# A change to a kernel

A Trainium2 kernel in raw Bass. Each change is traced through the code before it is run; then its result is given, and at the end why.

## The inputs

From the reference program:

~~~python
D_MODEL = 2048
BATCH = 1
SEQ = 256
DEPTH = 2
D_FOURIER = D_MODEL // 2
FOURIER_GROUPS = 8
FOURIER_GROUP_DIM = D_FOURIER // FOURIER_GROUPS
V_HEAD_DIM = 128
D_ATTN = D_MODEL // 2
N_HEADS = D_ATTN // V_HEAD_DIM
QK_NOPE_DIM = 128
QK_ROPE_DIM = 64
QK_HEAD_DIM = QK_NOPE_DIM + QK_ROPE_DIM
Q_LORA_RANK = D_MODEL // 4
KV_LORA_RANK = D_MODEL // 8
D_MIX = D_FOURIER + D_ATTN
IN_SPLITS = (D_FOURIER, D_FOURIER, Q_LORA_RANK, KV_LORA_RANK, QK_ROPE_DIM, D_ATTN)
D_IN = sum(IN_SPLITS)
ROPE_THETA = 10000.0
Q_BLOCK = 128
NORM_EPS = 1e-6
DEEPNORM_ALPHA = (2 * DEPTH) ** 0.25
DEEPNORM_BETA = (8 * DEPTH) ** -0.25
DEPTH_2 = 1
N_META = 16
POOL_WIDTH = D_MODEL // 2
POOL_WINDOWS = (2, 4, 8, 16)
N_POOL_GROUPS = len(POOL_WINDOWS)
POOL_GROUP_DIM = POOL_WIDTH // N_POOL_GROUPS
CONV_WIDTH = D_MODEL // 2
CONV_KERNEL = 31
D_FF = 4 * D_MODEL
IN_COLS = POOL_WIDTH + 2 * CONV_WIDTH + 2 * D_MODEL
RMS_EPS = 1e-6
LN_EPS = 1e-5
_drawn_inputs = setup_inputs
def setup_inputs(seed=0):
    out = dict(first_inputs(seed))
    for name, value in second_inputs(seed + 1).items():
        if name != "x":
            out[name + "_2"] = value
    return out
def setup_inputs(seed=0):
    import zlib
    import numpy as np
    out = dict(_drawn_inputs(seed))
    spreads = {}
    factors = {'b_ada': 6.314,
     'q_norm': 8.0,
     'w_q_b': 3.469,
     'kv_norm': 8.0,
     'b_dw_2': 3.34,
     'conv_ln_b_2': 6.497}
    for name, (base, spread) in spreads.items():
        noise = np.random.default_rng([zlib.crc32(name.encode()), seed]).standard_normal(out[name].shape)
        drawn = base * np.exp(spread * noise) if base else spread * noise
        out[name] = __import__('jax').numpy.asarray(drawn.astype(out[name].dtype))
    for name, factor in factors.items():
        out[name] = (out[name] * factor).astype(out[name].dtype)
    return out
~~~

## The kernel

This version passes the check below. Parts that the changes do not touch are left out, as marked.

~~~python
from contextlib import ExitStack, contextmanager
import numpy as np
import concourse.bass as bass
from concourse import mybir
F32 = mybir.dt.float32
F32R = mybir.dt.float32r
I32 = mybir.dt.int32
ALU = mybir.AluOpType
ACT = mybir.ActivationFunctionType
AX = mybir.AxisListType
P = 128
T = 256
META = 16
TM = T + META
D = 2048
KT = D // P
DEPTH = 2
HEADS = 8
GROUPS = 8
ROPE = 64
QT = 512 // P
CT = 256 // P
# ... lines 23 to 27 left out
ALPHA = (2 * DEPTH) ** 0.25
SM_SCALE = 1.0 / float(np.sqrt(192.0))
CH = 16 * P
HALF = CH // 2
# ... lines 32 to 38 stand in the diff
PER_LAYER = L_OUT + KT
B2_MIX = DEPTH * PER_LAYER
# ... lines 41 to 47 left out
ADA0 = 2 * KT
# ... lines 49 to 55 left out
    COL[_name] = NV
    NV += _n
# ... lines 58 to 63 stand in the diff
    return g % 2 if g >= B2_MIX else (o - (o > L_DFT)) % 2
class Chain:
    def __init__(self, eng, sem):
        self.eng, self.sem, self.n, self.i, self.per = eng, sem, 0, None, 0
    def link(self, ins, lag=0):
        self.n += 1
        ins.then_inc(self.sem, 1)
        n = self.n - lag
        self.eng.wait_ge(self.sem, n if self.i is None else self.i * self.per + n)
    @contextmanager
    def loop(self, start, end, per):
        base = self.n
# ... lines 76 to 80 left out
def build(nc, stream, ada0, ada, vectors, rows, taps, consts, positions, x, meta, out):
    with ExitStack() as ctx:
        def sb(name, cols, dt=F32):
            return ctx.enter_context(nc.sbuf_tensor(name, [P, cols], dt))
        def sem(name):
            return ctx.enter_context(nc.semaphore(name))
# ... lines 87 to 91 left out
        grow = sb("grow", D)
# ... lines 93 to 107 left out
        mod = sb("mod", 2 * DEPTH * KT)
        ones = sb("ones", P)
        csil = sb("csil", 2 * KT)
# ... lines 111 to 113 left out
        row = rs
        taps_w = rope[:, 0:TAPS * CONV]
        mu = grow[:, 0:T]
        ps = ctx.enter_context(nc.psum_tensor("ps", [P, 8 * 512], F32))
        def bank(b, a=0, n=T):
            return ps[:, b * 512 + a:b * 512 + a + n]
# ... lines 120 to 123 left out
        def staged_buf(q):
            return grow[:, q % 2 * 4 * T:(q % 2 + 1) * 4 * T]
        def turn_banks(n, q):
            return (((0, 1), (0, 1)), ((2, 3), (0, 1)), ((2, 3), (4, 5)), ((2, 5), (6, 7)))[n][q % 2]
# ... lines 128 to 134 stand in the diff
            return ((2, 3), (4, 5))[j % 2][t]
        def parts(t):
# ... lines 137 to 145 left out
        def sums(t, j=0, n=4):
# ... lines 147 to 157 left out
        ident, pairs = con[:, 0:P], con[:, P:2 * P]
        ada_ring = area[:, 0:2 * CH]
        ada_acc = area[:, 2 * CH:3 * CH]
# ... lines 161 to 177 left out
        weights_used = sem("weights_used")
        ada0_landed = [sem(f"ada0_landed{i}") for i in range(3)]
        ada0_used = sem("ada0_used")
# ... lines 181 to 188 stand in the diff
        x_in = sem("x_in")
        small = sem("small")
        ones_set, c_tanh, c_ready = sem("ones_set"), sem("c_tanh"), sem("c_ready")
# ... lines 192 to 202 left out
        lat_y, lat_h, lat_l = sem("lat_y"), sem("lat_h"), sem("lat_l")
        cw_ps, cw_h, cw_l = sem("cw_ps"), sem("cw_h"), sem("cw_l")
        kr_rot, kr_sum, kr_h, kr_l = sem("kr_rot"), sem("kr_sum"), sem("kr_h"), sem("kr_l")
# ... lines 206 to 208 left out
        y_mul, y_h, y_l = sem("y_mul"), sem("y_h"), sem("y_l")
        q_h, q_l, qr_rot = sem("q_h"), sem("q_l"), sem("qr_rot")
        v_h, v_l = sem("v_h"), sem("v_l")
# ... lines 212 to 236 left out
        def _(sp):
# ... lines 238 to 245 left out
            def load(g, par, waits):
# ... lines 247 to 255 left out
                sp.dma_start(raw[:, bass.ds((g % RAW) * CH, CH)],
                             stream[bass.ds(g, 1)].rearrange("a p n -> (a p) n")).then_inc(landed[par], 16)
# ... lines 258 to 275 left out
        def _(pool):
            def row(to, r, done):
                pool.dma_start(to, rows[r].partition_broadcast(P)).then_inc(done, 16)
            def weights(a, par):
                pool.dma_start(ada_ring[:, par * CH:(par + 1) * CH],
                               ada[bass.ds(a, 1)].rearrange("a p n -> (a p) n")).then_inc(ada_landed[par], 16)
            pool.wait_ge(ada0_used, ADA0)
            weights(0, 0)
            weights(1, 1)
            pool.wait_ge(ln_lo, 8)
# ... lines 286 to 295 stand in the diff
                weights(3 * KT + par, par)
            pool.wait_ge(ln_lo, 16)
# ... lines 298 to 307 stand in the diff
            pool.wait_ge(cn_l, CONV)
            row(grow[:, :], R_MIX, grow_in)
            pool.wait_ge(wo_out, 8)
            row(grow[:, :], R_MLP, grow_in)
        @block.tensor
        def _(pe):
# ... lines 314 to 317 left out
            def wb(par, k, n=P):
                at = par * CH + k * P
# ... lines 320 to 332 left out
            def chunk(g, par, o, ops):
# ... lines 334 to 336 left out
                blocks(par, o, ops, range(8, 16), False, True).then_inc(weights_used, 1)
# ... lines 338 to 356 left out
            def piece(l, q, j, kk):
                g, k = l * PER_LAYER + 2 * q + j, 4 * q + kk
                if kk % 2 == 0:
                    half(g, kk // 2)
                    pe.wait_ge(ln_lo, 8 * l + k // 2 + 1)
                for m in range(4):
                    at = j * CH + kk * BLK + m * P
                    o = mm3(lat_ps(4 * j + m), (w_hi[:, at:at + P], w_lo[:, at:at + P]), a_ops(k),
                            k == 0 and m % 2 == 0, k == KT - 1, True)
                if kk == 3:
                    o.then_inc(weights_used, 1)
# ... lines 368 to 389 left out
            def token_chunk(g, par, q, banks, ops, tail=False):
# ... lines 391 to 408 left out
                o.then_inc(weights_used, 1)
            def y_tok(k, t):
                at = k * T + t * P
                return y_hi[:, at:at + P], y_lo[:, at:at + P]
# ... lines 413 to 432 stand in the diff
                r, s = divmod(c, 4)
                if r and s == 0:
                    pe.wait_ge(row_in, r)
                pe.wait_ge(ada0_landed[c % 3], 16 * (c // 3 + 1))
                for k in range(4):
                    at = KT + 4 * s + k
# ... lines 439 to 441 left out
            def turn_row(r):
                pe.wait_ge(row_in, r + 1)
# ... lines 444 to 453 left out
            for c in range(ADA0):
# ... lines 455 to 457 left out
                if c == 5:
                    pe.wait_ge(m_sq, 1)
                    pe.matmul(bank(5, 0, META), ones[:, :], zs[:, 0:META], start=True, stop=True)\
# ... lines 461 to 474 stand in the diff
                if l:
# ... lines 476 to 485 left out
                for j, b in enumerate(CW_BANKS):
                    o = mm3(bank(b, 0, 512), wb(0, 8 + j // 2), wb(0, 4 * (j % 2), 512), True, True)
# ... lines 488 to 495 stand in the diff
                pe.wait_ge(lat_acc, 6 * (l + 1))
                pe.wait_ge(cw_l, 4 * l + 4)
                pe.matmul(bank(1, 0, 2 * T), ones[:, :], sc[:, 0:2 * T], start=True, stop=True)\
# ... lines 499 to 504 stand in the diff
                        o = mm3(bank(3, j * T), (u_hi[:, j * P:(j + 1) * P], u_lo[:, j * P:(j + 1) * P]),
                                (cw_hi[:, bass.ds(q * T, T)], cw_lo[:, bass.ds(q * T, T)]), True, True)
                    o.then_inc(t_ps, 1)
                to_tokens(0)
                def seq_dft(q, first):
                    pe.wait_ge(t_l, 8 * l + q + 1)
                    if first:
                        pe.wait_ge(lo_ready, 2 * (G + L_DFT) + 2)
                        pe.wait_ge(z_ready, 16 * l + 1)
                    else:
                        pe.wait_ge(y_mul, 16 * l + q)
                    for j in range(4):
                        tile_, trig = j // 2, j % 2
                        at, rhs = tile_ * T + trig * P, (2 * trig + tile_) * T
                        o = mm3(bank(2), (t_hi[:, at:at + P], t_lo[:, at:at + P]),
                                (dft_hi[:, rhs:rhs + T], dft_lo[:, rhs:rhs + T]), j == 0, j == 3)
                    o.then_inc(yf_ps, 1)
                def group(q, second=False):
# ... lines 523 to 541 stand in the diff
                    par = slot_of(G + L_HEAD)
                    half(g, 0)
                    if first:
                        pe.wait_ge(lat_l, 6 * (l + 1))
                        pe.wait_ge(z_ready, 16 * l + GROUPS)
# ... lines 547 to 551 left out
                    if not first:
                        pe.wait_ge(v_l, 8 * l + h)
# ... lines 554 to 560 left out
                    o.then_inc(weights_used, 1)
# ... lines 562 to 568 left out
                def attend(h, first=False):
                    pe.wait_ge(pt_l, 8 * l + h + 1)
                    pe.wait_ge(v_l, 8 * l + h + 1)
                    if not first:
                        pe.wait_ge(y_mul, 16 * l + GROUPS + h)
# ... lines 574 to 577 left out
                def head(h, first, second=False):
                    g = G + L_HEAD + 2 * h
                    par = slot_of(G + L_HEAD + 1)
                    project(h, first)
                    if first:
                        seq_dft(GROUPS - 1, False)
                    half(g + 1, 0)
                    if first:
                        pe.wait_ge(y_mul, 16 * l + GROUPS)
                    else:
                        pe.wait_ge(z_ready, 16 * l + GROUPS + h)
                    blocks(par, bank(2), a_ops, range(8), True, False)
                    if not first:
                        turn(h - 1)
                    half(g + 1, 1)
                    blocks(par, bank(2), a_ops, range(8, 16), False, True).then_inc(weights_used, 1)
                    pe.wait_ge(q_l, 3 * (8 * l + h) + 3)
                    if first:
                        pe.wait_ge(kr_l, l + 1)
                    for qt in range(2):
                        s = slice(qt * P, (qt + 1) * P)
                        mm3(bank(5, qt * T), (qn_hi[:, s], qn_lo[:, s]), (kn_hi, kn_lo), True, False)
# ... lines 600 to 621 stand in the diff
                        pe.wait_ge(y_l, 16 * l + 12)
                    token_chunk(g + c, slot_of(g + c), q, (out_bank(j, 0), out_bank(j, 1)), y_tok, c == 15)
                    if c == 0:
# ... lines 625 to 632 stand in the diff
                if first and par == 0:
# ... lines 634 to 658 left out
            o.then_inc(weights_used, 1)
# ... lines 660 to 663 left out
            def gate_b(i, b):
                g, g0 = B2_GATE + 4 * i + b, B2_GATE + b
# ... lines 666 to 733 left out
        def _(ac):
            def split(g, par, slot, dft=False, used=None):
                ac.wait_ge(landed[par], 8 * (g - par) + 16)
                if not (isinstance(g, int) and g < 2):
                    ac.wait_ge(weights_used, g - 1 if used is None else used)
                n = HALF // 2 if dft else HALF
                for h in range(2):
                    to = dft_hi[:, h * n:(h + 1) * n] if dft else w_hi[:, slot * CH + h * n:slot * CH + (h + 1) * n]
                    ac.copy(to, raw[:, bass.ds((g % RAW) * CH + h * n, n)]).then_inc(hi_ready, 1)
            def after(g, base):
                split(g + 2, base % 2, slot_of(base + 2))
# ... lines 745 to 791 left out
            for l in range(DEPTH):
                G = l * PER_LAYER
                if l:
                    ac.wait_ge(mod_ready, 3)
# ... lines 796 to 805 left out
                ac.wait_ge(weights_used, G + FIRST)
                ac.copy(u_hi, lat_ps(LAT)).then_inc(u_h, 1)
                def lat_square(m):
                    if m:
                        ac.wait_ge(lat_acc, 6 * l + m)
                    ac.activation(sc[:, 2 * T:3 * T], lat_ps(m), ACT.Square).then_inc(lat_sq, 1)
                def cw(j):
                    b, trig, g4 = CW_BANKS[j], j // 2, j % 2
                    ac.wait_ge(cw_ps, 4 * l + j + 1)
# ... lines 815 to 831 stand in the diff
                    ac.copy(y_hi[:, bass.ds(t * T, T)], sc[:, 2 * T:3 * T]).then_inc(y_h, 1)
                def group(q, first):
                    g, g0 = G + L_FOUR + 2 * q, G + L_FOUR + 2
                    if not first:
                        ac.wait_ge(weights_used, g + 1)
# ... lines 837 to 843 stand in the diff
                    ac.copy(t_hi, bank(3, 0, 2 * T)).then_inc(t_h, 1)
                group(0, True)
                with ac.Fori(1, GROUPS // 2 + 1) as q:
                    group(q, False)
                def latents(tiles_):
                    for m in tiles_:
                        ac.wait_ge(lat_y, 6 * l + m + 1)
                        ac.copy(lat_hi[:, m * T:(m + 1) * T], sc[:, (m % 2) * T:(m % 2 + 1) * T]).then_inc(lat_h, 1)
# ... lines 852 to 857 left out
                ac.copy(kr_hi, bank(4)).then_inc(kr_h, 1)
                y_part(GROUPS - 1)
                def turned(h):
                    ac.wait_ge(pt_ps, 8 * l + h + 1)
                    ac.copy(pt_hi, bank(3, 0, 2 * T)).then_inc(pt_h, 1)
                def head(h, first):
                    g, g0 = G + L_HEAD + 2 * h, G + L_HEAD
                    ac.wait_ge(weights_used, g + 1)
                    ac.copy(qn_hi, bank(0)).then_inc(q_h, 1)
                    ac.copy(kn_hi, bank(1)).then_inc(q_h, 1)
                    ac.wait_ge(qr_rot, 8 * l + h + 1)
                    ac.copy(qr_hi, sc[:, 3 * T:4 * T]).then_inc(q_h, 1)
                    after(g, g0)
                    if not first:
                        turned(h - 1)
                    ac.wait_ge(weights_used, g + 2)
                    if not first:
                        ac.wait_ge(z_ready, 16 * l + GROUPS + h)
                    ac.activation(th[:, 0:T], bank(2), ACT.Tanh, scale=0.5).then_inc(z_tanh, 1)
                    if not first:
                        ac.wait_ge(o_ps, 8 * l + h)
                    ac.wait_ge(q_l, 3 * (8 * l + h) + 2)
                    ac.copy(vv_hi, bank(1, T)).then_inc(v_h, 1)
                    after(g + 1, g0 + 1)
                    if not first:
                        y_part(GROUPS + h - 1)
                    ac.wait_ge(s_max, 8 * l + h + 1)
                    for qt in range(2):
                        ac.activation(sc[:, qt * T:(qt + 1) * T], bank(5, qt * T), ACT.Exp,
                                      bias=stat[:, 2 + qt:3 + qt], scale=SM_SCALE,
                                      accum_out=stat[:, 4 + qt:5 + qt]).then_inc(s_exp, 1)
                    ac.wait_ge(s_sum, 8 * l + h + 1)
                    for qt in range(2):
                        s = sc[:, qt * T:(qt + 1) * T]
                        ac.mul(s, s, stat[:, 6 + qt:7 + qt]).then_inc(p_ready, 1)
# ... lines 893 to 906 stand in the diff
                    root("post0b", 1, 1e-6)
# ... lines 908 to 923 left out
            def mix_tile(j, par, first):
                g, p0 = B2_MIX + MIX * j, B2_MIX + par
                ac.wait_ge(weights_used, g + 1)
                after(g, p0)
                ac.wait_ge(weights_used, g + 2)
                ac.activation(th[:, :], bank(1, 0, TM), ACT.Tanh, scale=0.5).then_inc(cv_tanh, 1)
                after(g + 1, p0 + 1)
                ac.wait_ge(weights_used, g + 3)
                if not first:
                    ac.wait_ge(pl_sum, j)
                ac.copy(pool_z, bank(2, 0, TM)).then_inc(pl_in, 1)
# ... lines 935 to 963 left out
            def gate_b(i, b, first=False):
                g, g0 = B2_GATE + 4 * i + b, B2_GATE + b
# ... lines 966 to 970 left out
            def branches(i, b):
                g, g0 = B2_GATE + 4 * i + 2 + b, B2_GATE + b
# ... lines 973 to 1076 left out
        def _(ve):
            own = Chain(ve, dve)
            def split(g, slot, dft=False, halves=range(2)):
                n = HALF // 2 if dft else HALF
                for h in halves:
                    ve.wait_ge(hi_ready, 2 * g + h + 1)
                    if dft:
                        to, hi = dft_lo[:, h * n:(h + 1) * n], dft_hi[:, h * n:(h + 1) * n]
                    else:
                        s = slice(slot * CH + h * n, slot * CH + (h + 1) * n)
                        to, hi = w_lo[:, s], w_hi[:, s]
                    ve.tensor_tensor(to, raw[:, bass.ds((g % RAW) * CH + h * n, n)], hi.bitcast(F32),
                                     ALU.subtract).then_inc(lo_ready, 1)
            def after(g, base):
                split(g + 2, slot_of(base + 2))
            def sub_hi(out_, exact, hi):
                return ve.tensor_tensor(out_, exact, hi.bitcast(F32), ALU.subtract)
            def over_tokens(t, k):
# ... lines 1095 to 1129 stand in the diff
                own.link(ve.reciprocal(part, part))
            def aggregate(name, t):
                ve.bn_aggr(ln[:, 48 + 2 * t:50 + 2 * t], parts(t)).then_inc(tok_var, 1)
                ve.wait_ge(tok_var, TOK[name] + 1)
            def total(name, t):
                ve.tensor_reduce(var(t), sums(t), AX.X, ALU.add).then_inc(tok_var, 1)
# ... lines 1136 to 1232 left out
            for q in range(4):
# ... lines 1234 to 1237 left out
                split(2 * q + 1, 1)
# ... lines 1239 to 1248 stand in the diff
                ve.tensor_tensor(sc[:, 3 * T:4 * T], lat_ps(LAT - 1), rope[:, :], ALU.mult).then_inc(kr_rot, 1)
                def lat_add(m):
                    ve.wait_ge(lat_sq, 6 * l + m + 1)
                    acc = sc[:, 0:T] if m < QT else sc[:, T:2 * T]
                    if m:
                        ve.wait_ge(lat_acc, 6 * l + m)
                    if m in (0, QT):
                        ve.tensor_copy(acc, sc[:, 2 * T:3 * T]).then_inc(lat_acc, 1)
                    else:
                        ve.tensor_tensor(acc, acc, sc[:, 2 * T:3 * T], ALU.add).then_inc(lat_acc, 1)
                def cw(j):
                    b, trig, g4 = CW_BANKS[j], j // 2, j % 2
                    to, hi = (t[:, g4 * 4 * T:(g4 + 1) * 4 * T].rearrange("p (g c) -> p g c", g=4)
# ... lines 1262 to 1278 stand in the diff
                    o(ve.tensor_scalar(part, whole, 1.0 / count, 1e-6, ALU.mult, ALU.add))
                def latents(tiles_):
# ... lines 1281 to 1283 left out
                    for m in (*tiles_, None):
                        if m is not None:
# ... lines 1286 to 1289 left out
                            ve.scalar_tensor_tensor(out=sc[:, (m % 2) * T:(m % 2 + 1) * T], in0=lat_ps(m),
                                                    scalar=gain, in1=row_, op0=ALU.mult, op1=ALU.mult)\
                                .then_inc(lat_y, 1)
# ... lines 1293 to 1298 left out
                def y_tile(t, o):
                    ve.scalar_tensor_tensor(out=sc[:, 2 * T:3 * T], in0=o, scalar=0.5, in1=zs[:, :],
                                            op0=ALU.mult, op1=ALU.mult).then_inc(y_mul, 1)
                def y_rest(t):
                    ve.wait_ge(y_h, 16 * l + t + 1)
                    sub_hi(y_lo[:, bass.ds(t * T, T)], sc[:, 2 * T:3 * T], y_hi[:, bass.ds(t * T, T)])\
                        .then_inc(y_l, 1)
                def gate(t, b):
# ... lines 1307 to 1336 stand in the diff
                group(GROUPS // 2, False)
# ... lines 1338 to 1346 stand in the diff
                ve.wait_ge(z_ready, 16 * l + GROUPS)
                y_tile(GROUPS - 1, bank(2))
                y_rest(GROUPS - 1)
                def turned(h):
# ... lines 1351 to 1357 stand in the diff
                    sub_hi(qn_lo, bank(0), qn_hi).then_inc(q_l, 1)
                    ve.wait_ge(q_h, 3 * (8 * l + h) + 2)
                    sub_hi(kn_lo, bank(1), kn_hi).then_inc(q_l, 1)
# ... lines 1361 to 1367 stand in the diff
                    split(g + 2, slot_of(g0), halves=(1,))
                    if not first:
                        ve.wait_ge(o_ps, 8 * l + h)
                        ve.wait_ge(z_ready, 16 * l + GROUPS + h)
                        y_tile(GROUPS + h - 1, bank(4))
                        ve.wait_ge(y_mul, 16 * l + GROUPS + h)
                    gate(GROUPS + h, 2)
                    ve.wait_ge(v_h, 8 * l + h + 1)
                    sub_hi(vv_lo, bank(1, T), vv_hi).then_inc(v_l, 1)
                    after(g + 1, g0 + 1)
                    if not first:
                        y_rest(GROUPS + h - 1)
                    ve.wait_ge(s_ps, 8 * l + h + 1)
                    own.link(ve.tensor_reduce(stat[:, 0:2], bank(5, 0, 2 * T).rearrange("p (q k) -> p q k", q=2),
                                              AX.X, ALU.max))
# ... lines 1383 to 1396 stand in the diff
                        ve.wait_ge(weights_used, G + L_OUT + 4 * j + 4)
                    else:
                        ve.wait_ge(first_tok, TOK0[f"out{l}"] + j + 1)
                    tmp = sc[:, t * BLK:(t + 1) * BLK]
# ... lines 1401 to 1411 left out
                def shifted(t, j):
                    return ve.scalar_tensor_tensor(out=xt(t, j), in0=xt(t, j), scalar=rstd_(t),
                                                   in1=lnb[:, j * BLK:(j + 1) * BLK], op0=ALU.mult, op1=ALU.add)
                g = G + L_OUT
                turned(HEADS - 1)
# ... lines 1417 to 1432 stand in the diff
                        z_block(c // 4 - 1, 1)
# ... lines 1434 to 1440 left out
                if l == 0:
# ... lines 1442 to 1449 left out
                    ve.sem_inc(aff_done, 1)
                    invert("pre1", 0)
                    invert("pre1b", 1)
# ... lines 1453 to 1459 stand in the diff
                        if q < 2:
# ... lines 1461 to 1465 left out
                else:
# ... lines 1467 to 1480 left out
                    for q in range(4):
                        split_scaled(2, 2 * q, "g_pre_mix")
                        split_scaled(2, 2 * q + 1, "g_pre_mix")
# ... lines 1484 to 1490 stand in the diff
                for k in range(lo, hi):
# ... lines 1492 to 1511 left out
            for j in range(CONV):
# ... lines 1513 to 1517 left out
                ve.scalar_tensor_tensor(out=pad[:, ahead:ahead + TM], in0=th[:, :], scalar=1.0, in1=bank(0, 0, TM),
                                        op0=ALU.add, op1=ALU.mult).then_inc(cv_in, 1)
# ... lines 1520 to 1579 left out
            def branches(i, b):
                g, g0 = B2_GATE + 4 * i + 2 + b, B2_GATE + b
# ... lines 1582 to 1637 left out
            def up(f, i, b):
# ... lines 1639 to 1645 left out
                at = bass.ds((2 * i + b) * T, T)
# ... lines 1647 to 1695 left out
            for t in range(2):
# ... lines 1697 to 1702 left out
                for j in range(4):
                    ve.scalar_tensor_tensor(out=xt(t, j), in0=wide[:, t * D + j * BLK:t * D + (j + 1) * BLK],
                                            scalar=rstd_(t), in1=xt(t, j), op0=ALU.mult, op1=ALU.add).then_inc(y_out, 1)
def by_tile(w):
    k, n = w.shape
    return w.reshape(k // P, P, n // P, P).transpose(2, 1, 0, 3).reshape(n // P, P, k)
# ... lines 1709 to 1711 left out
def padded(chunks):
    out = np.zeros((chunks.shape[0], P, CH), np.float32)
    out[:, :, :chunks.shape[2]] = chunks
    return out
# ... lines 1716 to 1723 left out
def weight_stream(i):
    parts = []
    cos_s, sin_s = dft(T)
    cos_c, sin_c = dft(P)
    seq = np.concatenate([t.reshape(2, P, T).transpose(1, 0, 2).reshape(P, 2 * T) for t in (cos_s, -sin_s)], axis=1)
    seq = seq.astype(np.float32)
    chan = np.concatenate([cos_c, sin_c], axis=1).astype(np.float32)
    for l in range(DEPTH):
        w = np.asarray(i["w_in"][l])
        u, z, cq, ckv, kr, za = np.split(w, np.cumsum([1024, 1024, 512, 256, ROPE]), axis=1)
        early = by_block(np.concatenate([cq, ckv, kr, swap_halves(kr), u[:, :P]], axis=1))
# ... lines 1735 to 1742 stand in the diff
        rp = np.concatenate([rp, swap_halves(rp)], axis=-1)
        head = np.concatenate([nope, rp, wkv[:, :, :, 0], wkv[:, :, :, 1]], axis=0)
        head = head.transpose(2, 1, 0, 3).reshape(HEADS, P, 12 * P)
        parts.append(np.stack([padded(head), by_tile(za)], axis=1).reshape(2 * HEADS, P, CH))
# ... lines 1747 to 1760 left out
    parts.append(np.concatenate([up, down.reshape(FF_BLOCKS, KT, P, CH)], axis=1).reshape(-1, P, CH))
    return np.concatenate(parts, axis=0)
# ... lines 1763 to 1801 left out
~~~

## The check

Each version is built for the chip and then run in the instruction-level simulator with its race detector on. The run must end, and the outputs must be finite and agree with the reference within bounds. A version can fail by a data race, a semaphore race, a deadlock, NaN or inf, wrong values, a read of memory that it has not written, or a refusal by the build. The simulator fills memory that was never written with NaN and refuses most reads of bytes that still belong to an earlier tile.

## Change 1, to the kernel above

~~~diff
--- before.py
+++ after.py
@@ -32,7 +32,7 @@
 RAW = 3
 FIRST = 8
 L_FMIX = FIRST
-L_DFT = FIRST + 1
+L_DFT = FIRST + 2
 L_FOUR = FIRST + 1
 L_HEAD = L_FOUR + 2 * GROUPS
 L_OUT = L_HEAD + 2 * HEADS
@@ -58,6 +58,8 @@
 NC_ = 2 * P + 3
 BLK = 512
 CW_BANKS = (0, 2, 3, 1)
+ROW_BANK = {2: 7, 3: 6, 4: 5}
+W_ADDS = ((1, 3, 4, 6, 8, 10, 12), (3, 4, 5, 6, 7, 8, 10, 12))
 R_GATE, R_LNG, R_LNB, R_MIX, R_MLP = 0, DEPTH, 2 * DEPTH, 3 * DEPTH, 3 * DEPTH + 1
 def slot_of(g):
     o = g % PER_LAYER
@@ -128,7 +130,7 @@
         def turned_tile(n, k):
             return bank(turn_banks(n, k // 4)[k % 4 // 2], k % 2 * T)
         def out_bank(j, t):
-            return ((6, 7), (0, 1))[j % 2][t]
+            return ((0, 1), (6, 7))[j % 2][t]
         def wo_bank(j, t):
             return ((6, 7), (3, 4))[j % 2][t]
         def down_bank(j, t):
@@ -181,8 +183,7 @@
         row_in = sem("row_in")
         col_ps, col_in = sem("col_ps"), sem("col_in")
         ada_landed = [sem("ada_landed0"), sem("ada_landed1")]
-        ada_step = sem("ada_step")
-        ada_clear = sem("ada_clear")
+        ada_step, ada_pe, ada_rows = sem("ada_step"), sem("ada_pe"), sem("ada_rows")
         ada_summed = sem("ada_summed")
         mod_ready = sem("mod_ready")
         vec_in = sem("vec_in")
@@ -286,10 +287,10 @@
             row(grow[:, :], R_GATE, grow_in)
             with pool.Fori(1, 3 * KT // 2) as i:
                 for par in range(2):
-                    pool.wait_ge(ada_step, 2 * i + par - 1)
+                    pool.wait_ge((ada_step, ada_pe)[par], i)
                     weights(2 * i + par, par)
             for par, r in enumerate((R_LNG, R_LNB)):
-                pool.wait_ge(ada_step, 3 * KT - 1 + par)
+                pool.wait_ge((ada_step, ada_pe)[par], 3 * KT // 2)
                 row((lng, lnb)[par], r, aff_in)
             pool.wait_ge(aff_done, 1)
             for par in range(2):
@@ -298,10 +299,10 @@
             row(grow[:, :], R_GATE + 1, grow_in)
             with pool.Fori(3 * KT // 2 + 1, 2 * KT) as i:
                 for par in range(2):
-                    pool.wait_ge(ada_step, 2 * i + par - 1)
+                    pool.wait_ge(ada_step, 2 * i + par - 1 - 3 * KT // 2)
                     weights(2 * i + par, par)
             for par, r in enumerate((R_LNG + 1, R_LNB + 1)):
-                pool.wait_ge(ada_step, 4 * KT - 1 + par)
+                pool.wait_ge(ada_step, 5 * KT // 2 - 1 + par)
                 row((lng, lnb)[par], r, aff_in)
             pool.wait_ge(qr_rot, 8 * DEPTH)
             pool.dma_start(taps_w, taps).then_inc(taps_in, 16)
@@ -413,20 +414,39 @@
             def a_tok(k, t):
                 at = k * TM + META + t * P
                 return a_hi[:, at:at + P], a_lo[:, at:at + P]
-            def ada_sum(r):
-                pe.wait_ge(ada_step, KT * (r - 1))
-                if r > 2:
-                    pe.wait_ge(mod_ready, r - 2)
+            def ada_add(n):
+                r = 2 + n // KT
+                pe.wait_ge(ada_landed[1], 16 * (n // 2 + 1))
+                for j in range(4):
+                    o = pe.matmul(ps[32 * j:32 * j + 1, ROW_BANK[r] * 512:(ROW_BANK[r] + 1) * 512],
+                                  csil[:, KT + n % KT:KT + n % KT + 1], ada_ring[:, CH + j * BLK:CH + (j + 1) * BLK],
+                                  start=n % KT == 1, stop=False)
+                o.then_inc(ada_pe, 1)
+            def finish_rows(r):
+                pe.wait_ge(ada_step, KT // 2 * (r - 1))
+                for j in range(4):
+                    o = pe.matmul(ps[32 * j:32 * j + 1, ROW_BANK[r] * 512:(ROW_BANK[r] + 1) * 512],
+                                  ones[:, 0:1], ada_acc[:, j * BLK:(j + 1) * BLK], start=False, stop=True)
+                o.then_inc(ada_rows, 1)
+            def row_part(j, a, n):
+                return row[32 * j:32 * j + 1, a:a + n]
+            def turn_rows(b, taken):
+                pe.wait_ge(row_in, taken)
                 for m in range(KT):
-                    o = pe.matmul(bank(7, m, 1), ada_acc[:, m * P:(m + 1) * P], ones[:, 0:1],
+                    j = m // 4
+                    o = pe.matmul(bank(b, m, 1), row_part(j, m % 4 * P, P), ones[32 * j:32 * j + 1, 0:1],
                                   start=True, stop=True)
                 o.then_inc(ada_summed, 1)
-            def gate_sum(l):
-                r = 3 * l + 2
-                pe.wait_ge(ada_step, KT * (r - 1))
-                pe.wait_ge(lat_y, 6 * (l + 1))
+            def spread_rows(taken):
+                pe.wait_ge(row_in, taken)
+                for j in range(4):
+                    o = pe.matmul(bank(2 + j, 0, BLK), ones[32 * j:32 * j + 1, :], row_part(j, 0, BLK),
+                                  start=True, stop=True)
+                o.then_inc(ada_summed, 1)
+            def gate_sum():
+                pe.wait_ge(ada_step, 5 * KT // 2)
                 for b in range(4):
-                    o = pe.matmul(bank(4 + b, 0, BLK), ones[:, :], ada_acc[:, b * BLK:(b + 1) * BLK],
+                    o = pe.matmul(bank(2 + b, 0, BLK), ones[:, :], ada_acc[:, b * BLK:(b + 1) * BLK],
                                   start=True, stop=True)
                 o.then_inc(ada_summed, 1)
             def ada_chunk(c):
@@ -461,14 +481,15 @@
                         .then_inc(m_acc, 1)
                 if c % 8 == 7:
                     turn_tokens(0, c // 8)
-                if c >= 10:
-                    n = c - 10
+                if c >= 12:
+                    n = c - 12
                     if n == 0:
                         pe.wait_ge(ln_var, NORM["meta"] + 1)
                     piece(0, n // 8, n % 8 // 4, n % 4)
-            piece(0, 2, 1, 2)
+            piece(0, 2, 1, 0)
             turn_row(ADA0 // 4 - 1)
-            piece(0, 2, 1, 3)
+            for kk in range(1, 4):
+                piece(0, 2, 1, kk)
             quarter_of(0, 3)
             for l in range(DEPTH):
                 G = l * PER_LAYER
@@ -488,8 +509,7 @@
                     o.then_inc(cw_ps, 1)
                 pe.wait_ge(cw_ps, 4 * (l + 1))
                 pe.nop().then_inc(weights_used, 1)
-                pe.nop().then_inc(weights_used, 1)
-                g = G + L_FOUR + 1
+                g = G + L_FMIX + 1
                 pe.wait_ge(cw_l, 4 * l + 2)
                 half(g, 0)
                 blocks(slot_of(g), bank(2), a_ops, range(8), True, False)
@@ -499,6 +519,8 @@
                     .then_inc(lat_stat, 1)
                 half(g, 1)
                 blocks(slot_of(g), bank(2), a_ops, range(8, 16), False, True).then_inc(weights_used, 1)
+                pe.wait_ge(weights_used, g + 1)
+                pe.nop().then_inc(weights_used, 1)
                 def to_tokens(q):
                     pe.wait_ge(u_l, 8 * l + q + 1)
                     for j in range(2):
@@ -523,19 +545,29 @@
                     g = G + L_FOUR + 2 * q
                     g0 = slot_of(G + L_FOUR + 2)
                     chunk(g, g0, bank(0), a_ops)
+                    if l == 0 and q == GROUPS - 1:
+                        finish_rows(2)
                     seq_dft(q - 1, second)
                     if second:
                         pe.wait_ge(ln_var, NORM[f"lat{l}"] + 1)
                     pe.wait_ge(z_ready, 16 * l + q)
                     chunk(g + 1, 1 - g0, bank(1), a_ops)
                     to_tokens(q)
-                group(1, True)
-                with pe.Fori(2, GROUPS - 1) as q:
-                    group(q)
-                gate_sum(l)
-                group(GROUPS - 1)
+                if l == 0:
+                    pe.wait_ge(kr_rot, 1)
+                    ada_add(1)
+                    for q in range(1, GROUPS):
+                        group(q, q == 1)
+                        if q < GROUPS - 1:
+                            ada_add(2 * q + 1)
+                        if q == GROUPS - 2:
+                            ada_add(2 * q + 3)
+                    ada_add(KT + 1)
+                else:
+                    group(1, True)
+                    with pe.Fori(2, GROUPS) as q:
+                        group(q)
                 pe.wait_ge(lat_l, 6 * (l + 1))
-                pe.wait_ge(mod_ready, 3 * l + 1)
                 pe.matmul(bank(4), pairs, sc[:, 3 * T:4 * T], start=True, stop=True).then_inc(kr_sum, 1)
                 def project(h, first):
                     g = G + L_HEAD + 2 * h
@@ -600,22 +632,27 @@
                         o = mm3(bank(5, qt * T), (qr_hi[:, s], qr_lo[:, s]), (kr_hi, kr_lo),
                                 False, True)
                     o.then_inc(s_ps, 1)
+                    if l == 0 and h == HEADS - 1:
+                        finish_rows(3)
                     if not first:
                         attend(h - 1, second)
-                head(0, True)
-                head(1, False, True)
-                with pe.Fori(2, HEADS - 1) as h:
-                    head(h, False)
                 if l == 0:
-                    ada_sum(3)
-                head(HEADS - 1, False)
+                    for h in range(HEADS):
+                        head(h, h == 0, h == 1)
+                        if h < HEADS - 1:
+                            ada_add(KT + 3 + 2 * h)
+                else:
+                    head(0, True)
+                    head(1, False, True)
+                    with pe.Fori(2, HEADS) as h:
+                        head(h, False)
                 g = G + L_OUT
-                if l == 0:
-                    pe.wait_ge(mod_ready, 2)
                 for c in range(16):
                     j, q = c // 4, c % 4
                     if q == 0 and j >= 2:
                         pe.wait_ge(z_done, 8 * l + 2 * (j - 1))
+                    if c == 0:
+                        pe.wait_ge(v_l, 8 * (l + 1))
                     if c == 3:
                         pe.wait_ge(y_l, 16 * (l + 1))
                     if c == 0:
@@ -625,8 +662,23 @@
                         turn(HEADS - 1)
                     if c == 1:
                         attend(HEADS - 1)
+                        if l == 0:
+                            turn_rows(5, 9)
+                    if c == 2:
+                        pe.wait_ge(y_mul, 16 * (l + 1))
+                        if l == 0:
+                            pe.wait_ge(mod_ready, 1)
+                            spread_rows(10)
+                        else:
+                            gate_sum()
+                    if l == 0 and c in W_ADDS[1]:
+                        if c == W_ADDS[1][0]:
+                            pe.wait_ge(mod_ready, 2)
+                        ada_add(2 * KT + 1 + 2 * W_ADDS[1].index(c))
+                    if l == 0 and c == 13:
+                        finish_rows(4)
                 if l == 0:
-                    ada_sum(4)
+                    turn_rows(4, 11)
             def mix_tile(j, par, first):
                 g = B2_MIX + MIX * j
                 p0 = B2_MIX + par
@@ -815,17 +867,19 @@
                     to = cw_hi[:, g4 * 4 * T:(g4 + 1) * 4 * T].rearrange("p (g c) -> p g c", g=4)
                     ac.copy(to[:, :, trig * P:(trig + 1) * P],
                             bank(b, 0, 512).rearrange("p (g c) -> p g c", g=4)).then_inc(cw_h, 1)
+                split(G + L_FMIX + 1, (G + L_FMIX + 1) % 2, 1)
                 lat_square(0)
+                cw(0)
                 lat_square(1)
-                cw(0)
                 cw(1)
-                split(G + L_DFT, (G + L_DFT) % 2, None, True, G + FIRST)
-                split(G + L_DFT + 1, (G + L_DFT + 1) % 2, 1, used=G + FIRST)
+                lat_square(2)
                 cw(2)
+                lat_square(3)
                 cw(3)
-                for m in range(2, QT + CT):
-                    lat_square(m)
-                split(G + L_DFT + 2, (G + L_DFT) % 2, 0)
+                lat_square(4)
+                lat_square(5)
+                split(G + L_DFT, (G + L_DFT) % 2, None, True)
+                split(G + L_DFT + 1, (G + L_DFT + 1) % 2, 0, used=G + L_FMIX + 1)
                 rstd(f"lat{l}", 2 * T)
                 def y_part(t):
                     ac.wait_ge(y_mul, 16 * l + t + 1)
@@ -837,7 +891,7 @@
                         ac.copy(u_hi, bank(0)).then_inc(u_h, 1)
                         after(g, g0)
                         y_part(q - 1)
-                    ac.wait_ge(weights_used, g + 2)
+                    ac.wait_ge(weights_used, (G + L_FMIX + 2) if first else g + 2)
                     ac.activation(th[:, 0:T], bank(2 if first else 1), ACT.Tanh, scale=0.5).then_inc(z_tanh, 1)
                     after(g + 1, g0 + 1)
                     ac.wait_ge(t_ps, 8 * l + q + 1)
@@ -893,14 +947,25 @@
                 head(0, True)
                 with ac.Fori(1, HEADS) as h:
                     head(h, False)
+                def take_rows(r):
+                    ac.wait_ge(ada_rows, r - 1)
+                    ac.copy(row[:, :], bank(ROW_BANK[r], 0, BLK)).then_inc(row_in, 1)
                 g = G + L_OUT
+                if l == 0:
+                    take_rows(3)
                 turned(HEADS - 1)
                 after(g, g)
                 after(g + 1, g + 1)
                 y_part(2 * HEADS - 1)
+                if l == 0:
+                    ac.wait_ge(ada_summed, 1)
+                    take_rows(2)
                 ac.activation(stat[:, 0:1], ones[:, 0:1], ACT.Sqrt)
                 for c in range(2, 15):
                     after(g + c, g + c)
+                    if l == 0 and c == 13:
+                        ac.wait_ge(ada_summed, 2)
+                        take_rows(4)
                 if l == 0:
                     root("post0", 0, 1e-6)
                     after(g + 15, g + 15)
@@ -1095,35 +1160,31 @@
                 return t.unsqueeze(1).to_broadcast([P, k, T])
             def tiles(t, k):
                 return t.rearrange("p (k t) -> p k t", k=k)
-            def add_ada(a, par):
-                ve.wait_ge(ada_landed[par], 8 * (a - par) + (16 - 8 * ADA0))
-                if not (isinstance(a, int) and a == ADA0):
-                    ve.wait_ge(ada_step, a - ADA0)
-                ve.scalar_tensor_tensor(out=ada_acc, in0=ada_ring[:, par * CH:(par + 1) * CH],
-                                        scalar=csil[:, bass.ds(KT + a % KT, 1)], in1=ada_acc,
-                                        op0=ALU.mult, op1=ALU.add).then_inc(ada_step, 1)
-            def clear_ada(r):
-                if r > 2:
-                    ve.wait_ge(ada_summed, r - 2)
-                ve.memset(ada_acc, 0.0).then_inc(ada_clear, 1)
-                ve.wait_ge(ada_clear, r - 1)
-            def read_mod(r):
-                ve.wait_ge(ada_summed, r - 1)
+            def add_ada(n, par, prev, first=0):
+                ve.wait_ge(ada_landed[par], 8 * (n - par) + 16)
+                chunk, c = ada_ring[:, par * CH:(par + 1) * CH], csil[:, bass.ds(KT + n % KT, 1)]
+                if first:
+                    if first > 2:
+                        ve.wait_ge(ada_rows, first - 2)
+                    ve.tensor_scalar(ada_acc, chunk, c, None, ALU.mult).then_inc(ada_step, 1)
+                else:
+                    ve.wait_ge(ada_step, prev)
+                    ve.scalar_tensor_tensor(out=ada_acc, in0=chunk, scalar=c, in1=ada_acc,
+                                            op0=ALU.mult, op1=ALU.add).then_inc(ada_step, 1)
+            def read_mod(r, b, summed):
+                ve.wait_ge(ada_summed, summed)
                 at = (r - r // 3) * KT
-                ve.scalar_tensor_tensor(out=mod[:, at:at + KT], in0=bank(7, 0, KT),
+                ve.scalar_tensor_tensor(out=mod[:, at:at + KT], in0=bank(b, 0, KT),
                                         scalar=1.0 if r % 3 == 1 else 0.0, in1=v("b_ada", at, KT),
                                         op0=ALU.add, op1=ALU.add).then_inc(mod_ready, 1)
-                clear_ada(r + 1)
             def read_gate(l):
-                r = 3 * l + 2
                 ve.wait_ge(grow_in, 16 * (l + 1))
-                ve.wait_ge(ada_summed, r - 1)
+                ve.wait_ge(ada_summed, 2 * l + 2)
                 for b in range(4):
                     s = slice(b * BLK, (b + 1) * BLK)
-                    o = ve.tensor_tensor(grow[:, s], grow[:, s], bank(4 + b, 0, BLK), ALU.add)
-                o.then_inc(mod_ready, 1)
-                if r + 1 < 3 * DEPTH:
-                    clear_ada(r + 1)
+                    o = ve.tensor_tensor(grow[:, s], grow[:, s], bank(2 + b, 0, BLK), ALU.add)
+                own.link(o)
+                ve.sem_inc(mod_ready, 1)
             def rstd(name, part, total_, count, eps):
                 ve.tensor_scalar(part, total_, 1.0 / count, eps, ALU.mult, ALU.add).then_inc(ln_var, 1)
                 ve.wait_ge(ln_std, NORM[name] + 1)
@@ -1239,10 +1300,8 @@
                 if q < 2:
                     ve.wait_ge(ln_lo, 2 * q + 2)
                     stage(0, q + 2)
-            clear_ada(2)
             for l in range(DEPTH):
                 G = l * PER_LAYER
-                A = (2 + 3 * l) * KT
                 split(G + L_FMIX, 0)
                 ve.wait_ge(u_h, 8 * l + 1)
                 sub_hi(u_lo, lat_ps(LAT), u_hi).then_inc(u_l, 1)
@@ -1262,17 +1321,19 @@
                               [:, :, trig * P:(trig + 1) * P] for t in (cw_lo, cw_hi))
                     ve.wait_ge(cw_h, 4 * l + j + 1)
                     sub_hi(to, bank(b, 0, 512).rearrange("p (g c) -> p g c", g=4), hi).then_inc(cw_l, 1)
+                split(G + L_FMIX + 1, 1)
                 lat_add(0)
+                cw(0)
                 lat_add(1)
-                cw(0)
                 cw(1)
+                lat_add(2)
+                cw(2)
+                lat_add(3)
+                cw(3)
+                lat_add(4)
+                lat_add(5)
                 split(G + L_DFT, None, True)
-                split(G + L_DFT + 1, 1)
-                cw(2)
-                cw(3)
-                for m in range(2, QT + CT):
-                    lat_add(m)
-                split(G + L_DFT + 2, 0)
+                split(G + L_DFT + 1, 0)
                 ve.wait_ge(lat_stat, l + 1)
                 rs_parts = [(rs[:, 0:T], bank(1), QT * P), (rs[:, T:2 * T], bank(1, T), CT * P)]
                 for (part, whole, count), o in zip(rs_parts, (own.link, lambda ins: ins.then_inc(ln_var, 1))):
@@ -1307,30 +1368,31 @@
                     ve.wait_ge(z_tanh, 16 * l + t + 1)
                     ve.scalar_tensor_tensor(out=zs[:, :], in0=th[:, 0:T], scalar=1.0, in1=bank(b),
                                             op0=ALU.add, op1=ALU.mult).then_inc(z_ready, 1)
-                def after_ada(g, base, a, par, with_ada):
-                    if with_ada:
-                        add_ada(a, par)
-                    after(g, base)
-                def group(q, first, adds=2, late=False):
-                    a0 = A + 3 if not late else A + 2
-                    a = 2 * q + a0
+                def group(q, first, second=None):
+                    n = 2 * q + (3 * KT if l else 0)
                     g, g0 = G + L_FOUR + 2 * q, G + L_FOUR + 2
                     if not first:
                         ve.wait_ge(u_h, 8 * l + q + 1)
                         sub_hi(u_lo, bank(0), u_hi).then_inc(u_l, 1)
-                        after_ada(g, g0, a, a0 % 2, adds > 0)
+                        if q is not GROUPS - 1 or l:
+                            add_ada(n, 0, 3 * KT // 2 + 2 * q if l else q)
+                        after(g, g0)
                         ve.wait_ge(yf_ps, 8 * l + q)
                         ve.wait_ge(z_ready, 16 * l + q)
                         y_tile(q - 1, bank(2))
                         y_rest(q - 1)
                     gate(q, 2 if first else 1)
-                    if first:
-                        add_ada(a, a0 % 2)
-                    after_ada(g + 1, g0 + 1, a + 1, (a0 + 1) % 2, adds > 1)
+                    if not first and l:
+                        add_ada(n + 1, 1, 3 * KT // 2 + 2 * q + 1)
+                    after(g + 1, g0 + 1)
                     ve.wait_ge(t_h, 8 * l + q + 1)
                     sub_hi(t_lo, bank(3, 0, 2 * T), t_hi).then_inc(t_l, 1)
-                for a in range(3):
-                    add_ada(A + a, a % 2)
+                    if first:
+                        add_ada(n, 0, 0, 5 if l else 2)
+                        if l:
+                            add_ada(n + 1, 1, 3 * KT // 2 + 1)
+                    if l == 0 and second is not None:
+                        add_ada(second, 0, second // 2, 3 if second == KT else 0)
                 group(0, True)
                 with ve.Fori(1, GROUPS // 2) as q:
                     group(q, False)
@@ -1338,9 +1400,8 @@
                 latents(range(3))
                 group(GROUPS // 2 + 1, False)
                 latents(range(3, QT + CT))
-                group(GROUPS // 2 + 2, False, 1)
-                read_gate(l)
-                group(GROUPS - 1, False, 2 if l == 0 else 0, late=True)
+                group(GROUPS // 2 + 2, False, 14)
+                group(GROUPS - 1, False, KT)
                 ve.wait_ge(kr_h, l + 1)
                 sub_hi(kr_lo, bank(4), kr_hi).then_inc(kr_l, 1)
                 ve.wait_ge(yf_ps, 8 * (l + 1))
@@ -1351,7 +1412,6 @@
                     ve.wait_ge(pt_h, 8 * l + h + 1)
                     sub_hi(pt_lo, bank(3, 0, 2 * T), pt_hi).then_inc(pt_l, 1)
                 def head(h, first, with_ada):
-                    a = 2 * h + (A + KT + 2)
                     g, g0 = G + L_HEAD + 2 * h, G + L_HEAD
                     ve.wait_ge(q_h, 3 * (8 * l + h) + 1)
                     ve.tensor_tensor(sc[:, 3 * T:4 * T], bank(0, T), rope[:, :], ALU.mult).then_inc(qr_rot, 1)
@@ -1361,7 +1421,7 @@
                     ve.wait_ge(q_h, 3 * (8 * l + h) + 3)
                     sub_hi(qr_lo, sc[:, 3 * T:4 * T], qr_hi).then_inc(q_l, 1)
                     if with_ada:
-                        add_ada(a, 0)
+                        add_ada(KT + 2 + 2 * h, 0, KT // 2 + 1 + h)
                     split(g + 2, slot_of(g0), halves=(0,))
                     if not first:
                         turned(h - 1)
@@ -1383,14 +1443,10 @@
                     ve.tensor_scalar(stat[:, 2:4], stat[:, 0:2], -SM_SCALE, None, ALU.mult).then_inc(s_max, 1)
                     ve.wait_ge(s_exp, 2 * (8 * l + h) + 2)
                     ve.reciprocal(stat[:, 6:8], stat[:, 4:6]).then_inc(s_sum, 1)
-                    if with_ada:
-                        add_ada(a + 1, 1)
                 head(0, True, l == 0)
                 with own.loop(1, HEADS - 1, 1) as h:
                     head(h, False, l == 0)
-                if l == 0:
-                    read_mod(3)
-                head(HEADS - 1, False, l == 0)
+                head(HEADS - 1, False, False)
                 def z_block(j, t):
                     n = 8 * l + 2 * j + t
                     if t:
@@ -1417,16 +1473,20 @@
                 after(g, g)
                 ve.wait_ge(o_ps, 8 * (l + 1))
                 ve.wait_ge(z_ready, 16 * (l + 1))
-                if l == 0:
-                    add_ada(A + 2 * KT + 2, 0)
                 y_tile(2 * HEADS - 1, bank(4))
                 after(g + 1, g + 1)
                 y_rest(2 * HEADS - 1)
+                if l == 0:
+                    add_ada(2 * KT, 0, KT, 4)
+                    read_mod(3, 5, 1)
                 for c in range(1, 15):
                     if c > 1:
                         after(g + c, g + c)
-                    if l == 0 and c < 14:
-                        add_ada(A + 2 * KT + 2 + c, c % 2)
+                    if c == 3:
+                        read_gate(l)
+                    if l == 0 and c in W_ADDS[0]:
+                        n = 2 * KT + 2 + 2 * W_ADDS[0].index(c)
+                        add_ada(n, 0, n // 2)
                     if c % 4 == 3:
                         z_block(c // 4, 0)
                     if c % 4 == 0:
@@ -1453,7 +1513,7 @@
                     stage(1, 0)
                     after(g + 15, g + 15)
                     stage(1, 1)
-                    read_mod(4)
+                    read_mod(4, 4, 3)
                     for q in range(4):
                         split_modulated(1, 2 * q)
                         split_modulated(1, 2 * q + 1)
@@ -1484,7 +1544,6 @@
                         if q < 2:
                             stage(2, q + 2)
             ahead = TAPS - 1 - META
-            ve.wait_ge(ada_summed, 3 * DEPTH - 2)
             own.link(ve.memset(pad[:, 0:ahead], 0.0))
             ve.wait_ge(taps_in, 16)
             def taps(j, lo, hi):
@@ -1735,8 +1794,8 @@
         parts.append(early.reshape(2, 4, P, CH).transpose(1, 0, 2, 3).reshape(FIRST, P, CH))
         fm = np.asarray(i["w_fmix"][l]).transpose(1, 0, 2).reshape(P, GROUPS * P)
         parts.append(padded(np.concatenate([fm, chan], axis=1)[None]))
-        parts.append(padded(seq[None]))
-        parts.append(np.stack([by_tile(u), by_tile(z)], axis=1).reshape(2 * GROUPS, P, CH)[1:])
+        four = np.stack([by_tile(u), by_tile(z)], axis=1).reshape(2 * GROUPS, P, CH)
+        parts.extend([four[1:2], padded(seq[None]), four[2:]])
         wq = np.asarray(i["w_q_b"][l]).reshape(QT, P, HEADS, P + ROPE)
         wkv = np.asarray(i["w_kv_b"][l]).reshape(CT, P, HEADS, 2, P)
         nope, rp = wq[..., :P], wq[..., P:]
~~~

### Trace

1. The diff, in order.
- `L_DFT` moves from o=9 to o=10. `ROW_BANK` and `W_ADDS` are new, and `out_bank` swaps its pairs.
- Semaphores `ada_pe` and `ada_rows` are added and `ada_clear` goes. Pool waits are recounted.
- PE gains `ada_add`, `finish_rows`, `turn_rows`, `spread_rows`; `gate_sum` moves to banks 2-5.
- The ada0 pieces start at c=12. The z chunk precedes the DFT nop. The PE group and head loops unroll for l=0.
- ACT and DVE reorder splits, squares and `cw`. ACT gains `take_rows`. DVE keeps even chunks only in layer 0.
- The host stream swaps `seq` and `four[1:2]`.

2. Stream and slots. Offsets are 8 fmix, 9 z0, 10 seq, 11 onward `four[2:]`, so `L_HEAD` = 25 holds. `slot_of` gives 8→0, 9→1, 11→0, 12→1. `weights_used` reaches G+9 (nop), G+10 (z0), G+11 (nop). ACT splits G+9 at `weights_used` G+8, so slot 1's last tenant G+7 is done. It splits G+11 with `used=G+L_FMIX+1` = G+9, when fmix is done. Group 0 waits G+10 and then splits G+12 at G+11, which the nop supplies. DVE follows the order 8, 9, 10, 11, matching `2 * g + h + 1`.

3. Could the new square/`cw` order lock? ACT runs sq0, cw0, sq1, cw1, sq2, cw2, sq3, cw3, sq4, sq5, and DVE adds in that order. `lat_square(m)` waits `lat_acc` 6l+m, the preceding add. PE's bank 2 chunk waits `cw_l` 4l+2, covering banks 0 and 2. Bank 1 waits 4l+4. No cycle.

4. Ada0 shift. n=c-12 ends at 19, leaving (2,1,0..3), all issued. Piece chunks end at c=15, 19, 23, 27, 31 where they ended at 13, 17 and so on. ACT's order here is left out. `row_in` gates for chunks fall at c=16, 20 and so on, so each completion still comes before the next such gate.

5. Row 2 counts. DVE does n=0 in group 0, 2..12 in groups 1..6, then 14: eight steps, with `prev` = n // 2. PE does 1, then 3..13 after groups 1..6, then 15: eight. `finish_rows(2)` waits `ada_step` 8. DVE n=16 waits `ada_rows` 1 before overwriting `ada_acc`. Pool issues 2i on `ada_step` i and 2i+1 on `ada_pe` i. For n=14 it needs weights(13) issued, hence `ada_pe` 6, n=11, after group 5. This closes.

6. Row 3. DVE does 16, then 18..30 for h=0..6, `prev` 9+h: sixteen steps in all. PE does 17, then 19..31. `finish_rows(3)` waits 16. DVE at head h needs n=15+2h on PE, done after head h-2. No cycle.

7. Row 4. DVE does 32, then n=34..46 at c=1,3,4,6,8,10,12; `prev` for 34 is 17, correct. PE does 33..47 at c=3,4,5,6,7,8,10,12. DVE n=36 at c=3 needs weights(35), which needs `ada_pe` 17, i.e. n=33. PE waits `mod_ready` 2 for that, and `read_gate` stands before the add in DVE's c=3. DVE reaches it past `after(g+3)`, which needs PE's chunk 3; PE issues that chunk before its wait. PE n=39 at c=6 needs `ada_step` 19, n=36 at DVE c=3. PE n=47 needs `ada_step` 23, n=44 at DVE c=10. `finish_rows(4)` at c=13 waits 24. All meet.

8. Layer 1. n=48 has first=5 and waits `ada_rows` 3. n=49 waits 25, group q waits 24+2q and 25+2q, and the end is 40. Pool at i=25 waits 25 and 26, and the last rows 39 and 40. `gate_sum` waits 40. The landing threshold 8*(n-par)+16 equals 16 per chunk of that parity.

9. PSUM rows. Bank 7 held the kr and u tiles; `kr_rot` and the u_l wait in `to_tokens(0)` precede `ada_add(1)`. Could n=17 overwrite bank 6 while latents read it? Group 7 waits `z_ready` 16l+7, whose gate(6) follows `latents(range(3, QT + CT))` on DVE. For r=4, bank 5 is rewritten only after `mod_ready` 2. `start=n % KT == 1` fires at 1, 17, 33, clearing only that bank and quadrant by the Trainium skill's PSUM page, so the four partition rows keep separate bits. `finish_rows` then accumulates with `start=False`.

10. Row transport. `row_in` stands at 8 after ada0, then 9 (r=3), 10 (r=2), 11 (r=4), as PE asks. ACT overwrites `row` after `ada_summed` 1, then 2. ACT's whole-bank copy touches partitions earlier filled by latents or scores, so nothing unwritten is read. `turn_rows(5, 9)` follows attend's `pt_l` wait, past the exp of bank 5. `spread_rows` follows `y_mul` 16 (bank 4) and `mod_ready` 1 (bank 5). Layout: row j holds columns 512j, and bank 2+j receives them.

11. Could neighbouring row tiles in `turn_rows` collide in one bank? m=3 uses partition 0 and m=4 partition 32, both into bank b. The Trainium skill's PSUM page says different row tiles must not write one bank at once, and reports a hardware error. All are on PE in program order with disjoint columns. `turn_row`, which handles the ada0 rows, has its body left out, so the printed lines do not show whether the check models this. A risk remains.

12. `out_bank`. Banks 0/1 at c=0 wait `v_l` 8(l+1), after DVE's last reads of q, k, v. Banks 6/7 at c=4 follow `row_in` 10, after ACT read both. Reuse at j=2,3 waits `z_done` 2 and 4, after blocks 0 and 1. Bank 4 for `turn_rows(4, 11)` follows `mod_ready` 2.

13. Removed fences. Old `read_mod` ended in `clear_ada`, whose wait followed the `mod` write. Now `read_mod(4, 4, 3)` leads into `split_modulated`, whose body is left out. A DVE read-after-write needs a semaphore by the VectorE page. ACT has `mod_ready` 3 at layer 1's start, so an hi result from ACT would order DVE's read; the exact line is unseen. For row 3, `read_gate` waits `ada_summed` 2, which follows PE's `mod_ready` 1. `read_gate` itself links before `z_block(0, 0)`.

14. The removed `ada_summed` wait before `pad` is covered: `read_gate(1)` waited 2*1+2=4, all PE reads of `ada_acc`. Totals of `ada_summed` (4) and `mod_ready` (4) are unchanged.

15. Weighing: counts, banks and order close in the printed lines. The riskiest new access is PE's accumulation into banks 7, 6 and 5 beside live work, closed by `kr_rot`, `z_ready` 16l+7 and `mod_ready` 2. What remains is the unseen `split_modulated` ordering and the row tiles. The forecast is a pass, with a data race as the chief alternative.

Verdict before the run: it passes the check (chance of passing: 77 in 100).

### Result

The version failed with a data race.

~~~text
PsumBankConflict: PSUM bank conflict (core 0): PE WRITE(ps) and the earlier PE WRITE(ps) both use PSUM bank 5, partitions 0-31, and nothing orders them: the earlier instruction is PE instruction #2475 and engine PE is only synchronized with PE instructions through #2441. PSUM collision: two Tensor Engine matmuls from different row tiles (stationary operands at SBUF partitions 0 and 32, tiling mode 32x128) write the same PSUM bank quadrant (partitions 0-127 and 0-127) without ordering. The PE array runs different row tiles of one tiling mode concurrently; on trn2 this is NRT error 1004 (PSUM_COLLISION) at 4 or more fp32 columns per matmul and silently wrong sums at 1-2 columns.
Prior Instruction I-3042 :  PE Matmult out=[dt.float32@ps_set+2563:[[4096, 128], [1, 1]]] in=[dt.float32@ones_set:[[128, 1], [1, 1]], dt.float32@rs_set+384:[[512, 1], [1, 128]]] start_tensor_calc=True stop_tensor_calc=True tile_size=(32, 128) tile_position=(0, 0) 
Current Instruction I-3043 :  PE Matmult out=[dt.float32@ps_set+2564:[[4096, 128], [1, 1]]] in=[dt.float32@ones_set+4096:[[128, 1], [1, 1]], dt.float32@rs_set+16384:[[512, 1], [1, 128]]] start_tensor_calc=True stop_tensor_calc=True tile_size=(32, 128) tile_position=(32, 0) 
~~~

## Trying a fix

Step 11 found it: `turn_rows(5, 9)` moves from partition 0 (column 2563, m=3) to 32 (column 2564, m=4), both in bank 5 within the printed PE sequence. All writes need one row tile; `turn_rows(4, 11)` shares the slip, while `spread_rows` uses separate banks.

~~~diff
--- before.py
+++ after.py
@@ -435,5 +435,5 @@
                 for m in range(KT):
                     j = m // 4
-                    o = pe.matmul(bank(b, m, 1), row_part(j, m % 4 * P, P), ones[32 * j:32 * j + 1, 0:1],
+                    o = pe.matmul(bank(b, m, 1), row[:, m % 4 * P:(m % 4 + 1) * P], ident[:, 32 * j:32 * j + 1],
                                   start=True, stop=True)
                 o.then_inc(ada_summed, 1)
~~~

Column 32j of `ident` selects partition 32j, so all sixteen products use the full 128-row tile and both calls are closed. No semaphore count changes. The product now reads every partition of `row`, which `take_rows` copied whole from banks holding earlier finite tiles; NaN there would spread. That `ident` is F32 likely follows from `pairs`, a slice of the same `con`. A hidden fault around `split_modulated` is the larger risk. Chance of passing: 77 in 100.

The patched version passed the check.

The run confirms that `turn_rows` no longer sets row tiles against each other and that values agree; the patched version was not run on a chip. It cures both calls and gives up only the one-partition tiles there, and any overlap between them. "All writes need one row tile" is too strong: separate banks, or a wait between tiles, would also serve. That `ident` is an identity rests on left-out lines, which the passing values support.

## Why change 1 failed

The rule is in the message and in the Trainium skill's PSUM page: different row tiles may not write one bank and quadrant at the same time, and software must order them. Disjoint columns do not help. Before the change, `ada_sum` took `ada_acc[:, m * P:(m + 1) * P]` with `ones[:, 0:1]`, so every product used all 128 partitions.

A chip would be exposed too (not run): these matmuls are one column wide, and message and page both give silently wrong sums at 1-2 columns.

The trace in hindsight. Step 11 reached the right pair and cited the right rule. It then set it aside with "All are on PE in program order with disjoint columns" and doubt about whether the check models it. Program order is no defence here, since the rule concerns TensorE's own concurrent row tiles, and columns do not matter inside one bank and quadrant.

It also looked to the hidden `turn_row` for a precedent, though `turn_rows` itself is printed in full, and the removed `ada_sum` shows that the change introduced the row tiles for rows 3 and 4. The one wait in `turn_rows` stands before its loop.

Step 15 then said that "counts, banks and order close in the printed lines", which is false for the banks, and demoted a fault present on every call to a residual risk. Step 13's doubt about `split_modulated` is no fault that the check reports: the patched version leaves `read_mod(4, 4, 3)` as it was, and it passed. The semaphore counts in steps 5 to 8 hold.

To carry over. When a change makes matmul operands cover fewer than 128 partitions, so that they start at different ones of 0, 32, 64 and 96, list each output's bank and quadrants: two different row tiles of one tiling mode writing the same one without a wait or an explicit drain between them are a conflict, whatever their issue order or columns.
